# A change to a kernel

A Trainium2 kernel in raw Bass. Each change is traced through the code before it is run; then its result is given, and at the end why.

## The inputs

From the reference program:

~~~python
D_MODEL = 1024
BATCH = 1
SEQ = 128
DEPTH = 2
DEC_BATCH = 1
DEC_SEQ = 512
PAST_LEN = 128
GRID_W = 64
ATT_HEADS = 8
ATT_QK_DIM = 64
ATT_V_DIM = 2 * ATT_QK_DIM
ATT_QK_WIDTH = ATT_HEADS * 2 * ATT_QK_DIM
ATT_WIDTH = ATT_HEADS * ATT_V_DIM
ROPE_BASE = 10000.0
ROPE_AXIS_DIM = ATT_QK_DIM // 2
Q_BLOCK = 128
CONV_WIDTH = D_MODEL
CONV_K = 3
REC_HEADS = 8
REC_DK = 128
REC_DV = D_MODEL // REC_HEADS
REC_KW = REC_HEADS * REC_DK
REC_WIDTH = REC_HEADS * REC_DV
REC_CHUNK = 32
N_BRANCH = 3
PEER_HEADS = 8
PEER_N_KEYS = 128
PEER_N_EXPERTS = PEER_N_KEYS * PEER_N_KEYS
PEER_KEY_DIM = 256
PEER_HALF = PEER_KEY_DIM // 2
PEER_TOPK = 16
PEER_BLOCK = 128
LN_EPS = 1e-5
DEEPNORM_ALPHA = (2 * DEPTH) ** 0.25
DEEPNORM_BETA = (8 * DEPTH) ** -0.25
IN_SIZES = (ATT_QK_WIDTH, ATT_QK_WIDTH, ATT_WIDTH,
            CONV_WIDTH, CONV_WIDTH, CONV_WIDTH,
            REC_KW, REC_KW, REC_KW, REC_WIDTH, REC_WIDTH,
            N_BRANCH * D_MODEL)
W_IN_COLS = sum(IN_SIZES)
~~~

The reference program's inputs, by name, type and shape:

~~~text
x_prompt: float32 [1, 128, 1024]
x_sample: float32 [1, 512, 1024]
c: float32 [1, 1024]
cache_attn_k: float32 [1, 2, 128, 8, 128]
cache_attn_v: float32 [1, 2, 128, 8, 128]
state_hgrn: float32 [1, 2, 2, 8, 128, 128]
c_ctx: float32 [1024]
mod_w: float32 [2, 1024, 6144]
mod_b: float32 [2, 6144]
w_in: float32 [2, 1024, 14336]
attn_lambda: float32 [2, 4, 64]
attn_subln: float32 [2, 128]
conv_w: float32 [2, 3, 1024]
conv_b: float32 [2, 1024]
rec_lb: float32 [2, 2, 1024]
rec_norm: float32 [2, 128]
w_branch: float32 [2, 3, 1024, 1024]
w_out: float32 [2, 1024, 1024]
ln_g: float32 [2, 2, 1024]
ln_b: float32 [2, 2, 1024]
peer_wq: float32 [2, 1024, 2048]
peer_keys: float32 [2, 8, 2, 128, 128]
peer_u: float32 [2, 16384, 1024]
peer_v: float32 [2, 16384, 1024]
~~~

## The kernel

This version passes the check below. Parts that the changes do not touch are left out, as marked.

~~~python
import math
from contextlib import ExitStack, contextmanager
import numpy as np
import concourse.bass as bass
from concourse import mybir
F32 = mybir.dt.float32
F32R = mybir.dt.float32r
U32 = mybir.dt.uint32
ALU = mybir.AluOpType
ACT = mybir.ActivationFunctionType
AX = mybir.AxisListType
P = 128
D = 1024
KT = D // P
DEPTH = 2
LAT = 512
CTX = 128
TOK = LAT + CTX
NB = TOK // P
CHUNK = 512
HALF = CHUNK // 2
HEADS = 8
QK = 64
SCALE = QK ** -0.5
LEVELS = 7
# ... lines 26 to 31 left out
TINY = 2.0 ** -63
# ... lines 33 to 35 left out
class Steps:
    def __init__(self, eng, sem, base=0):
        self.eng, self.sem, self.base, self.n = eng, sem, base, 0
    def mark(self, ins):
        self.n += 1
        ins.then_inc(self.sem, 1)
        return self.base + self.n
    def __call__(self, ins):
        self.eng.wait_ge(self.sem, self.mark(ins))
@contextmanager
def stage(nc, *names):
    with ExitStack() as ctx:
        sems = [ctx.enter_context(nc.semaphore(n)) for n in names]
        nums = sorted(s.num for s in sems)
        starts = [n for n in nums if n - 1 not in nums]
        ends = [n + 1 for n in nums if n + 1 not in nums]
        with nc.Block(no_gpsimd_drain=True) as block:
            yield block, sems
        for a, b in zip(starts, ends):
            nc.all_engine_barrier(sems_to_clear=range(a, b))
class Job:
    def __init__(self, weights, act_split, channel_major, engine, evac):
        self.weights, self.act_split, self.channel_major = weights, act_split, channel_major
        self.engine, self.evac = engine, evac
# ... lines 60 to 64 left out
def low_part(nc, low, full, high):
    return nc.vector.tensor_tensor(low, full, high.bitcast(F32), ALU.subtract)
# ... lines 67 to 165 left out
        rows = ctx.enter_context(nc.sbuf_tensor("mod_rows_sb", [2, 6 * D], F32))
# ... lines 167 to 211 left out
    high, low = h_split
# ... lines 213 to 333 left out
        def sb(name, shape):
            return ctx.enter_context(nc.sbuf_tensor(name, shape, F32))
        q_t, k_t = sb("att_q", [P, HEADS, TOK]), sb("att_k", [P, HEADS, TOK])
# ... lines 337 to 351 left out
    UNITS = NB
    KEYS = LAT + CTX
    with ExitStack() as ctx:
        def sb(name, shape):
            return ctx.enter_context(nc.sbuf_tensor(name, shape, F32))
        room = ring[0][:].rearrange("p k n -> p (k n)")
        k_new, v_old, old = room[:, 0:D], room[:, D:2 * D], room[:, 2 * D:3 * D]
        cos, sin = room[:, 3 * D:3 * D + LAT], room[:, 3 * D + LAT:3 * D + 2 * LAT]
        kc = old.rearrange("p (h j) -> p h j", h=HEADS)
        rot = sb("att_rot", [P, P])
# ... lines 362 to 364 left out
        qs, ks = [sb(f"att_qs{j}", [P, TOK]) for j in range(2)], [sb(f"att_ks{j}", [P, KEYS + CTX]) for j in range(2)]
# ... lines 366 to 370 left out
        ps_s = ctx.enter_context(nc.psum_tensor("att_ps_s", [P, 2, 1024], F32))
        ps_t = ctx.enter_context(nc.psum_tensor("att_ps_t", [P, 1024], F32))
        ps_o = ctx.enter_context(nc.psum_tensor("att_ps_o", [P, 512], F32))
# ... lines 374 to 469 left out
                def exps(i, j, u):
                    n = UNITS * (2 * i + j) + u
                    k0, k1 = keys_of(u)
                    slot = (j + u) % 2
                    for m in range(2):
                        act.wait_ge(maxed, 2 * n + m + 1)
                        act.activation(prob[slot][:, m, 0:k1 - k0], ps_s[:, m, 0:k1 - k0], ACT.Exp,
                                       bias=mx[:, slot, m:m + 1], scale=SCALE,
                                       accum_out=rs[:, slot, m:m + 1]).then_inc(exped, 1)
                def body(i, j, more):
                    for u in range(UNITS):
                        k0, k1 = keys_of(u)
                        act.wait_ge(transposed, UNITS * (2 * i + j) + u + 1)
                        act.activation(prob_t[:, 0:k1 - k0], ps_t[:, 0:k1 - k0], ACT.Copy).then_inc(pt_ready, 1)
                        if more or u + 1 < UNITS:
                            exps(*following(i, j, u))
# ... lines 486 to 512 left out
                def body(i, j, more):
                    h = 2 * i + j
                    step = Steps(dve, dve_steps, STEPS_OF_HEAD * h + first.n)
                    for u in range(UNITS):
                        n = UNITS * h + u
                        k0, k1 = keys_of(u)
                        w, slot = k1 - k0, (j + u) % 2
                        pr, inv = prob[slot], ri[:, slot, :]
                        dve.wait_ge(exped, 2 * n + 4)
                        step(nc.vector.reciprocal(inv, rs[:, slot, :]))
                        step(nc.vector.tensor_scalar(inv[:, 1:2], inv[:, 1:2], neg_lam[:], None, ALU.mult))
                        step(nc.vector.tensor_scalar(pr[:, 1, 0:w], pr[:, 1, 0:w], inv[:, 1:2], None, ALU.mult))
                        nc.vector.scalar_tensor_tensor(pr[:, 0, 0:w], pr[:, 0, 0:w], inv[:, 0:1], pr[:, 1, 0:w], ALU.mult, ALU.add).then_inc(mixed, 1)
                        if more or u + 1 < UNITS:
                            maxima(step, *following(i, j, u))
                        if more and u < 2:
                            times_sine(h + 1, u)
                        dve.wait_ge(pv_done, n + 1 + 2 * UNITS)
                        if u == 0:
                            nc.vector.tensor_copy(k_new[:, bass.ds(h * P, P)], ps_o[:, P:2 * P]).then_inc(kn_done, 1)
                        nc.vector.tensor_copy(o_tok[:, u, bass.ds(h * P, P)], ps_o[:, 0:P]).then_inc(o_out, 1)
                    assert not more or step.n == STEPS_OF_HEAD, step.n
# ... lines 535 to 539 left out
def normalise(nc, name, o_tok, weight, factor):
    with ExitStack() as ctx:
        def sb(n, shape):
            return ctx.enter_context(nc.sbuf_tensor(f"{name}_{n}", shape, F32))
# ... lines 544 to 571 left out
def to_channel_major(nc, name, src_tok, dst_split, ident):
    high, low = dst_split
    with ExitStack() as ctx:
        psum = [ctx.enter_context(nc.psum_tensor(f"{name}_ps{i}", [P, D], F32)) for i in range(2)]
        with stage(nc, f"{name}_tp", f"{name}_high", f"{name}_low") as (block, (transposed, high_done, low_done)):
# ... lines 577 to 585 left out
            def _(act):
                for b in range(NB):
                    act.wait_ge(transposed, b + 1)
                    act.activation(high[:, :, b * P:(b + 1) * P], psum[b % 2][:].rearrange("p (k t) -> p k t", k=KT),
                                   ACT.Copy).then_inc(high_done, 1)
            @block.vector
            def _(dve):
                for b in range(NB):
                    cols = slice(b * P, (b + 1) * P)
                    dve.wait_ge(high_done, b + 1)
                    low_part(nc, low[:, :, cols], psum[b % 2][:].rearrange("p (k t) -> p k t", k=KT), high[:, :, cols]).then_inc(low_done, 1)
def split_activation(nc, name, src_t, dst_split):
    high, low = dst_split
    with stage(nc, f"{name}_high", f"{name}_low") as (block, (high_done, low_done)):
        @block.scalar
        def _(act):
            for k in range(KT):
                act.activation(high[:, k, :], src_t[:, k, :], ACT.Copy).then_inc(high_done, 1)
        @block.vector
        def _(dve):
            for k in range(KT):
                dve.wait_ge(high_done, k + 1)
                low_part(nc, low[:, k, :], src_t[:, k, :], high[:, k, :]).then_inc(low_done, 1)
def recurrent_branch(nc, l, T, h_split, q_t, o_tok, ring, ident):
    with ExitStack() as ctx:
        i_tok = ctx.enter_context(nc.sbuf_tensor("rec_i", [P, NB, D], F32))
# ... lines 612 to 621 left out
        with ExitStack() as inner:
            kk = inner.enter_context(nc.sbuf_tensor("rec_k", [P, NB, D], F32))
            for d, first in enumerate((RFF, RFB)):
                def sig(c):
                    def evac(eng, ps, m, step, half):
# ... lines 627 to 635 stand in the diff
            def evac(eng, ps, m, step, half):
                return nc.scalar.activation(gate[:, m, half_cols(c, half)], ps[:, 0:HALF], ACT.Silu)
            return evac
        projections(nc, "rg", [Job(w_in(T, l, RG + c), h_split, False, "scalar", gated(c)) for c in range(2)], ring)
        with stage(nc, "rg_mul") as (block, (multiplied,)):
            @block.vector
# ... lines 642 to 824 stand in the diff
        with stage(nc, "op_in") as (block, (loaded,)):
            @block.sync
            def _(sp):
                for cond in range(2):
                    sp.dma_start(gate[:, cond, :], mod_row(T, cond, 2)).then_inc(loaded, 16)
                sp.wait_ge(loaded, 32)
        def evac(c):
            def f(eng, ps, m, step, half):
                cols = half_cols(c, half)
# ... lines 834 to 837 left out
def residual_norm(nc, l, T, name, which, y_tok, x_tok, x_from, h_tok, gate_part, x_to):
    with ExitStack() as ctx:
        def sb(n, shape):
            return ctx.enter_context(nc.sbuf_tensor(f"{name}_{n}", shape, F32))
# ... lines 842 to 845 left out
        with stage(nc, f"{name}_in", f"{name}_dve", f"{name}_var", f"{name}_root", f"{name}_xd", f"{name}_out") as (
# ... lines 847 to 849 left out
            def _(sp):
                one = bass.ds(l, 1)
                sp.dma_start(gb[:, 0, :], T["ln_g"][one, which, :].to_broadcast([P, D])).then_inc(loaded, 16)
                sp.dma_start(gb[:, 1, :], T["ln_b"][one, which, :].to_broadcast([P, D])).then_inc(loaded, 16)
                if x_from is not None:
                    for b in range(NB):
                        sp.dma_start(x_tok[:, b, :], x_from(b)).then_inc(loaded, 16)
                if h_tok is not None:
                    for cond in range(2):
                        for j in range(2):
                            sp.dma_start(vec[:, cond, j, :], mod_row(T, cond, 3 + j)).then_inc(loaded, 16)
# ... lines 861 to 905 left out
def expert_scores(nc, l, T, q_t, scores):
    S = 2 * PH
    with ExitStack() as ctx:
        keys = ctx.enter_context(nc.sbuf_tensor("es_keys", [P, S, P], F32))
        psum = [ctx.enter_context(nc.psum_tensor(f"es_ps{i}", [P, S * P], F32)) for i in range(2)]
# ... lines 911 to 929 left out
def experts(nc, l, T, h_tok, y_tok, scores, ident, u_in, v_in, ring):
    units, pairs = NB * PH, PH // 2
    with ExitStack() as ctx:
        def sb(name, shape, dt=F32):
            return ctx.enter_context(nc.sbuf_tensor(name, shape, dt))
# ... lines 935 to 938 left out
        h_now, zero = sb("ex_h", [P, D]), sb("ex_zero", [P, 512])
# ... lines 940 to 943 left out
        total = [sb(f"ex_total{j}", [P, 1]) for j in range(2)]
        wgt = [sb(f"ex_w{j}", [P, TOPK]) for j in range(2)]
        diag = [sb(f"ex_diag{i}", [P, P]) for i in range(DIAGS)]
        index, centred = sb("ex_index", [P, units * TOPK], U32), sb("ex_centred", [P, units * TOPK])
        lists, top, top_i = sb("ex_lists", [P, 2, P]), sb("ex_top", [P, 2, TOPK]), sb("ex_topi", [P, 2, TOPK], U32)
# ... lines 949 to 955 left out
        with stage(nc, "ex_in", "ex_hnow", "ex_idx", "ex_udone", "ex_vdone", "ex_gelu", "ex_wgt", "ex_diagd", "ex_ydone", "ex_yout",
# ... lines 957 to 1060 left out
            def _(pe):
# ... lines 1062 to 1064 left out
                with pe.Fori(0, NB) as b:
# ... lines 1066 to 1068 left out
                    with pe.Fori(0, pairs) as i:
                        for j in range(2):
                            n = PH * b + 2 * i + j
                            for s in range(TOPK):
                                pe.wait_ge(v_in[s], (l * units + n) * 16 + 16)
                                pe.wait_ge(diag_ready, TOPK * n + s + 1)
                                for c in (0, 512):
                                    last = nc.tensor.matmul(ps_y[:, c:c + 512], diag[s % DIAGS][:], v_row[s][:, c:c + 512], start=False, stop=False)
                                last.then_inc(v_used, 1)
                    for c in (0, 512):
                        last = nc.tensor.matmul(ps_y[:, c:c + 512], zero[:, 0:P], zero[:], start=False, stop=True)
                    last.then_inc(y_done, 1)
# ... lines 1081 to 1083 left out
def copy_rows(nc, name, pairs):
    with stage(nc, f"{name}_done") as (block, (done,)):
        @block.sync
        def _(sp):
            for dst, src in pairs:
                sp.dma_start(dst, src).then_inc(done, 16)
            sp.wait_ge(done, 16 * len(pairs))
def trunk(nc, T, depth=DEPTH, stop=None):
    with ExitStack() as ctx:
        def sb(name, shape, dt=F32):
            return ctx.enter_context(nc.sbuf_tensor(name, shape, dt))
        def split_tensor(scope, name):
            return [scope.enter_context(nc.sbuf_tensor(f"{name}_{part}", [P, KT, TOK], F32R)) for part in ("high", "low")]
        ident = sb("ident", [P, P])
        main = sb("main", [P, KT, TOK])
        y_tok = main[:].rearrange("p k t -> p (k t)").rearrange("p (b n) -> p b n", b=NB)
        ring = [sb(f"ring{i}", [P, KT, CHUNK]) for i in range(2)]
# ... lines 1101 to 1107 stand in the diff
                h_split = split_tensor(mixer, "mixer_h")
                modulate_and_transpose(nc, T, rows, h_split, ident, 0)
                if stop == "mod": return
                with ExitStack() as branch:
                    o_tok = branch.enter_context(nc.sbuf_tensor("rec_o", [P, NB, D], F32))
                    recurrent_branch(nc, l, T, h_split, main, o_tok, ring, ident)
# ... lines 1114 to 1121 left out
                with ExitStack() as branch:
                    o_tok = branch.enter_context(nc.sbuf_tensor("att_o", [P, NB, D], F32))
# ... lines 1124 to 1135 left out
            with ExitStack() as peer:
                scores = peer.enter_context(nc.sbuf_tensor("scores", [P, NB, 2 * PH * P], F32))
                with ExitStack() as inner:
                    h_split = split_tensor(inner, "peer_h")
# ... lines 1140 to 1145 left out
                    q_t = inner.enter_context(nc.sbuf_tensor("peer_q", [P, 2 * PH, TOK], F32))
# ... lines 1147 to 1157 left out
def constants():
    eye = np.eye(P, dtype=np.float32)
    levels = np.zeros((2, P, LEVELS + 1, P), np.float32)
    mask = np.zeros((2, P, LEVELS + 1, P), np.float32)
    s, t = np.meshgrid(np.arange(P), np.arange(P), indexing="ij")
    for a in range(LEVELS):
        half = 1 << a
        mid = (t // (2 * half)) * (2 * half) + half
        levels[0, :, a, :] = np.where(t >= mid, (s >= mid) & (s <= t), (s > t) & (s < mid))
        mask[0, :, a, :] = (s // (2 * half) == t // (2 * half)) & (s < mid) & (t >= mid)
    levels[0, :, LEVELS, :] = s <= t
# ... lines 1169 to 1174 stand in the diff
    cos, sin = np.zeros((P, LAT), np.float32), np.zeros((P, LAT), np.float32)
    rot = np.zeros((P, P), np.float32)
    for c in range(P):
        axis, place = (c % QK) // half, c % half
        ang = (tok // GRID_W if axis == 0 else tok % GRID_W).astype(np.float32) * freqs[place % quarter]
        cos[c], sin[c] = np.cos(ang), np.sin(ang)
        if place < quarter:
            rot[c + quarter, c] = -1.0
        else:
# ... lines 1184 to 1190 stand in the diff
    }
def layouts(a):
    def chunks(w):
        *lead, d, n = w.shape
        w = w.reshape(*lead, KT, P, n // CHUNK, CHUNK)
        r = len(lead)
        return w.transpose(*range(r), r + 2, r + 1, r, r + 3)
    conv = np.concatenate([a["conv_w"], a["conv_b"][:, None, :]], axis=1)
    return {
# ... lines 1200 to 1202 left out
        "state": a["state_hgrn"][0].transpose(0, 1, 3, 2, 4).reshape(DEPTH, 2, P, D),
        "mod_w": chunks(a["mod_w"]), "mod_b": a["mod_b"], "w_in": chunks(a["w_in"]), "lam": a["attn_lambda"],
        "subln": a["attn_subln"], "conv": conv.reshape(DEPTH, 4, KT, P).transpose(0, 3, 2, 1), "rec_lb": a["rec_lb"],
        "rec_norm": a["rec_norm"], "w_branch": chunks(a["w_branch"]), "w_out": chunks(a["w_out"]), "ln_g": a["ln_g"],
        "ln_b": a["ln_b"], "peer_wq": chunks(a["peer_wq"]),
        "peer_keys": a["peer_keys"].reshape(DEPTH, 2 * PH, P, P).transpose(0, 3, 1, 2),
        "peer_u": a["peer_u"].reshape(DEPTH * EXPERTS, D), "peer_v": a["peer_v"].reshape(DEPTH * EXPERTS, D),
# ... lines 1210 to 1216 stand in the diff
    tensors.update({n: nc.dram_tensor(n, s, F32, kind="Internal").ap() for n, s in SCRATCH.items()})
    trunk(nc, tensors, depth, stop)
def kernel(**inputs):
    import concourse.bacc as bacc
    from concourse.bass_utils import run_bass_kernel_spmd
    arrays = layouts({k: np.asarray(v) for k, v in inputs.items()})
# ... lines 1223 to 1228 left out
    state = out["new_state"].reshape(DEPTH, 2, P, HEADS, P).transpose(0, 1, 3, 2, 4)
# ... lines 1230 to 1232 left out
~~~

## The check

Each version is built for the chip and then run in the instruction-level simulator with its race detector on. The run must end, and the outputs must be finite and agree with the reference within bounds. A version can fail by a data race, a semaphore race, a deadlock, NaN or inf, wrong values, a read of memory that it has not written, or a refusal by the build. The simulator fills memory that was never written with NaN and refuses most reads of bytes that still belong to an earlier tile. The race detector takes semaphore waits and drains, with what follows from them, as order. Queue order serves between TensorE's matmuls and transposes, except in the row-tile case below; on another engine it does not order a compute instruction's write after an earlier compute instruction's read, whatever the distance. It also counts as data races, when nothing orders them, two engines on one PSUM bank and 32-partition quadrant, reads included; two matmuls from different row tiles of one tiling mode into one bank and quadrant; and two Pool instructions in which different Q7 cores both read or both write the same 16 partitions, the cores being counted from each operand's start partition. A wait on an engine's compute instruction covers its earlier compute instructions. Most reads of SBUF or PSUM bytes last written under another tensor's name are refused, padding included.

## Change 1, to the kernel above

~~~diff
--- before.py
+++ after.py
@@ -627,9 +627,7 @@
                         return nc.scalar.activation(kk[:, m, half_cols(c, half)], ps[:, 0:HALF], ACT.Sigmoid)
                     return evac
                 projections(nc, f"rf{d}", [Job(w_in(T, l, first + c), h_split, False, "scalar", sig(c)) for c in range(2)], ring)
-                with nc.sbuf_tensor(f"rec_lf{d}", [P, NB, D], F32) as lf:
-                    forget_gates(nc, l, T, d, kk, lf, ring)
-                    scan(nc, l, T, d, q_t, i_tok, kk, lf, o_tok, ring, ident)
+                scan(nc, l, T, d, q_t, i_tok, kk, o_tok, ring, ident)
         normalise(nc, f"recn", o_tok, T["rec_norm"][bass.ds(l, 1), :], None)
         gate = i_tok
         def gated(c):
@@ -642,183 +640,317 @@
             def _(dve):
                 for b in range(NB):
                     nc.vector.tensor_tensor(o_tok[:, b, :], o_tok[:, b, :], gate[:, b, :], ALU.mult).then_inc(multiplied, 1)
-def forget_gates(nc, l, T, d, kk, lf, ring):
-    r = ring[0][:].rearrange("p k n -> p (k n)").rearrange("p (a n) -> p a n", a=4)
-    with ExitStack() as ctx:
-        sel = ctx.enter_context(nc.sbuf_tensor(f"fg{d}_sel", [P, DEPTH], F32))
-        with stage(nc, "fg_in", "fg_dve", "fg_cent", "fg_exp", "fg_f", "fg_ln") as (block, (loaded, dve_steps, centred, exped, f_ready, ln_done)):
+def prepare(nc, T, ident):
+    with ExitStack() as ctx:
+        def sb(name, shape):
+            return ctx.enter_context(nc.sbuf_tensor(name, shape, F32))
+        lb_in, rows = sb("lb_in", [2, DEPTH, D]), sb("lb_out", [2, DEPTH, 2, D])
+        top, total, sel = sb("lb_top", [2, 1, D]), sb("lb_total", [2, D]), sb("lb_sel", [2, DEPTH])
+        with stage(nc, "pre_in", "pre_lb", "pre_exp", "pre_dve", "pre_rows", "pre_out") as (
+                block, (copied, lb_loaded, exped, dve_steps, rows_done, lb_out)):
             @block.sync
             def _(sp):
-                sp.dma_start(sel[:], T["sel"]).then_inc(loaded, 16)
-                for j in range(DEPTH):
-                    sp.dma_start(r[:, j, :], T["rec_lb"][j, d:d + 1, :].to_broadcast([P, D])).then_inc(loaded, 16)
+                sp.dma_start(lb_in[:], T["rec_lb"].rearrange("j d n -> d j n")).then_inc(lb_loaded, 16)
+                sp.dma_start(sel[:], T["sel"][0:2, :]).then_inc(lb_loaded, 16)
+                for dst, src in ((T["x_rows"][0:LAT, :], T["x_sample"]), (T["x_rows"][LAT:TOK, :], T["x_prompt"]), (ident[:], T["ident"])):
+                    sp.dma_start(dst, src).then_inc(copied, 16)
+                sp.wait_ge(rows_done, 1)
+                sp.dma_start(T["lb_rows"].rearrange("d l a n -> d (l a n)"), rows[:].rearrange("p l a n -> p (l a n)")).then_inc(lb_out, 16)
+                sp.wait_ge(lb_out, 16)
+                sp.wait_ge(copied, 48)
             @block.scalar
             def _(act):
-                act.wait_ge(centred, 1)
-                act.activation(r[:, 0:2, :], r[:, 0:2, :], ACT.Exp).then_inc(exped, 1)
-                for b in range(NB):
-                    act.wait_ge(f_ready, b + 1)
-                    act.activation(lf[:, b, :], lf[:, b, :], ACT.Ln).then_inc(ln_done, 1)
+                act.wait_ge(dve_steps, 2)
+                act.activation(lb_in[:], lb_in[:], ACT.Exp).then_inc(exped, 1)
             @block.vector
             def _(dve):
                 step = Steps(dve, dve_steps)
-                dve.wait_ge(loaded, 16 * 3)
-                step(nc.vector.tensor_tensor(r[:, 2, :], r[:, 0, :], r[:, 1, :], ALU.max))
-                nc.vector.tensor_tensor(r[:, 0:2, :], r[:, 0:2, :], r[:, 2:3, :].to_broadcast([P, 2, D]), ALU.subtract).then_inc(centred, 1)
+                dve.wait_ge(lb_loaded, 32)
+                step(nc.vector.tensor_tensor(top[:, 0, :], lb_in[:, 0, :], lb_in[:, 1, :], ALU.max))
+                step(nc.vector.tensor_tensor(lb_in[:], lb_in[:], top[:].to_broadcast([2, DEPTH, D]), ALU.subtract))
                 dve.wait_ge(exped, 1)
-                step(nc.vector.tensor_tensor(r[:, 2, :], r[:, 0, :], r[:, 1, :], ALU.add))
-                step(nc.vector.reciprocal(r[:, 2, :], r[:, 2, :]))
-                step(nc.vector.tensor_tensor(r[:, 1, :], r[:, 1, :], r[:, 2, :], ALU.mult))
-                step(nc.vector.tensor_scalar(r[:, 1, :], r[:, 1, :], sel[:, bass.ds(l, 1)], None, ALU.mult))
-                step(nc.vector.tensor_scalar(r[:, 0, :], r[:, 1, :], -1.0, 1.0, ALU.mult, ALU.add))
-                for b in range(NB):
-                    step(nc.vector.tensor_tensor(lf[:, b, :], kk[:, b, :], r[:, 0, :], ALU.mult))
-                    step(nc.vector.tensor_tensor(lf[:, b, :], lf[:, b, :], r[:, 1, :], ALU.add))
-                    step(nc.vector.tensor_scalar(kk[:, b, :], lf[:, b, :], -1.0, 1.0, ALU.mult, ALU.add))
-                    nc.vector.tensor_scalar(lf[:, b, :], lf[:, b, :], TINY, None, ALU.max).then_inc(f_ready, 1)
-def scan(nc, l, T, d, q_t, i_tok, kk, lf, o_tok, ring, ident):
-    units = NB * HEADS
+                step(nc.vector.tensor_tensor(total[:], lb_in[:, 0, :], lb_in[:, 1, :], ALU.add))
+                step(nc.vector.reciprocal(total[:], total[:]))
+                step(nc.vector.tensor_tensor(total[:], lb_in[:, 1, :], total[:], ALU.mult))
+                for j in range(DEPTH):
+                    step(nc.vector.tensor_scalar(rows[:, j, 0, :], total[:], sel[:, j:j + 1], None, ALU.mult))
+                    last = nc.vector.tensor_scalar(rows[:, j, 1, :], rows[:, j, 0, :], -1.0, 1.0, ALU.mult, ALU.add)
+                last.then_inc(rows_done, 1)
+def scan(nc, l, T, d, q_t, i_tok, kk, o_tok, ring, ident):
+    blocks = list(range(NB)) if d == 0 else list(range(NB - 1, -1, -1))
+    UNITS = NB * HEADS
+    SUB, COMPS = 32, 6
+    CW = COMPS * SUB
+    CTX_BLOCK = NB - 1
     edge = P - 1 if d == 0 else 0
-    with ExitStack() as ctx:
-        def sb(name, shape):
-            return ctx.enter_context(nc.sbuf_tensor(f"scan{d}_{name}", shape, F32))
-        levels, suffix, mask = sb("levels", [P, LEVELS + 1, P]), sb("suffix", [P, P]), sb("mask", [P, LEVELS + 1, P])
-        state = sb("state", [P, 2, D])
+    upper, lower = (1, 0) if d == 0 else (0, 1)
+    with ExitStack() as ctx:
+        def sb(name, shape, dt=F32):
+            return ctx.enter_context(nc.sbuf_tensor(f"scan{d}_{name}", shape, dt))
+        levels, suffix = sb("levels", [P, (LEVELS + 1) * P], F32R), sb("suffix", [P, P], F32R)
+        cmask, bmask = sb("cmask", [P, CW]), sb("bmask", [P, P // SUB, SUB])
+        state, state_ctx = sb("state", [P, D]), sb("statec", [P, D])
         room = [r[:].rearrange("p k n -> p (k n)") for r in ring]
         def carve(j, at, n):
             return room[j][:, at * P:(at + n) * P]
         expd = [carve(j, 0, 8) for j in range(2)]
-        xq = [carve(j, 8, 8) for j in range(2)]
-        xk = [carve(j, 16, 7) for j in range(2)]
-        k_tr = [carve(j, 23, 1) for j in range(2)]
-        masked_w = [carve(j, 24, 8) for j in range(2)]
-        lfs = [sb(f"lfs{j}", [P, P]) for j in range(2)]
-        ks = [sb(f"ks{j}", [P, P]) for j in range(2)]
-        rest = [sb(f"rest{j}", [P, P]) for j in range(2)]
-        k_dec = [sb(f"kdec{j}", [P, P]) for j in range(2)]
+        xk = [carve(j, 8, 7) for j in range(2)]
+        xq = [carve(j, 15, 8) for j in range(2)]
+        lb, olb = carve(0, 23, 8), carve(1, 23, 8)
+        lf = sb("lf", [P, D])
+        lf_high, lf_low = ([sb(f"{n}{j}", [P, D], F32R) for j in range(2)] for n in ("lfh", "lfl"))
+        k_dec, k_tr = ([sb(f"{n}{j}", [P, D]) for j in range(2)] for n in ("kdec", "ktr"))
+        part, summed, spread = sb("part", [P, CW]), sb("summed", [P, SUB]), sb("spread", [P, P])
         weights = [sb(f"w{j}", [P, P]) for j in range(2)]
-        ps_d = ctx.enter_context(nc.psum_tensor(f"scan{d}_ps_d", [P, 1024], F32))
-        ps_r = ctx.enter_context(nc.psum_tensor(f"scan{d}_ps_r", [P, 512], F32))
-        ps_a = ctx.enter_context(nc.psum_tensor(f"scan{d}_ps_a", [P, 1024], F32))
-        ps_o = ctx.enter_context(nc.psum_tensor(f"scan{d}_ps_o", [P, 512], F32))
-        ps_s = ctx.enter_context(nc.psum_tensor(f"scan{d}_ps_s", [P, 512], F32))
-        def where(i, j):
-            b = i // 4 if d == 0 else NB - 1 - i // 4
-            return b, b // (NB - 1), (i % 4) * 2 + j
-        def blk(t, b, h):
-            return t[:, bass.ds(b, 1), bass.ds(h * P, P)].rearrange("p a n -> p (a n)")
-        def over_units(eng, body):
-            with eng.Fori(0, units // 2 - 1) as i:
-                body(i, 0, True)
-                body(i, 1, True)
-            body(units // 2 - 1, 0, False)
-            body(units // 2 - 1, 1, False)
-        with stage(nc, "sc_in", "sc_copied", "sc_s1", "sc_exped", "sc_xk", "sc_xq", "sc_a", "sc_masked",
-                   "sc_as", "sc_o", "sc_unit", "sc_out") as (block, sems):
-            loaded, staged, spans, exped, xk_done, xq_done, a_done, masked, w_done, o_done, unit_done, s_out = sems
+        decay = sb("decay", [P, 4])
+        zero = sb("zero", [P, P])
+        ps_d = [ctx.enter_context(nc.psum_tensor(f"scan{d}_ps_d{j}", [P, 1024], F32)) for j in range(2)]
+        ps_a = [ctx.enter_context(nc.psum_tensor(f"scan{d}_ps_a{j}", [P, 512], F32)) for j in range(2)]
+        ps_o = [ctx.enter_context(nc.psum_tensor(f"scan{d}_ps_o{j}", [P, 512], F32)) for j in range(2)]
+        def cols(t, h, n=1):
+            return t[:, h * P:(h + n) * P]
+        def where(n):
+            return blocks[n // HEADS], n % HEADS
+        def span_item(n):
+            return 10 * (n // HEADS) + 2 + n % HEADS
+        with stage(nc, "sc_in", "sc_cast", "sc_f", "sc_fready", "sc_ln", "sc_high", "sc_low", "sc_span", "sc_exped", "sc_kdec",
+                   "sc_xk", "sc_xq", "sc_a", "sc_w", "sc_o", "sc_state", "sc_oout", "sc_dve", "sc_zero", "sc_out") as (block, sems):
+            (loaded, cast, f_sums, f_ready, ln_done, high_done, low_done, spans, exped, kdec_done,
+             xk_done, xq_done, a_done, w_done, o_done, s_done, o_out, dve_steps, zeroed, s_out) = sems
             @block.sync
             def _(sp):
                 one = bass.ds(l, 1)
-                sp.dma_start(levels[:], T["levels"][d]).then_inc(loaded, 16)
-                sp.dma_start(suffix[:], T["suffix"][d]).then_inc(loaded, 16)
-                sp.dma_start(mask[:], T["mask"][d]).then_inc(loaded, 16)
-                sp.dma_start(state[:, 0, :], T["state"][one, d].rearrange("a p n -> (a p) n")).then_inc(loaded, 16)
-                sp.wait_ge(unit_done, 2 + units)
-                sp.dma_start(T["new_state"][one, d].rearrange("a p n -> (a p) n"), state[:, 1, :]).then_inc(s_out, 16)
+                sp.dma_start(lb, T["lb_rows"][d, one, 0, :].to_broadcast([P, D])).then_inc(loaded, 16)
+                sp.dma_start(olb, T["lb_rows"][d, one, 1, :].to_broadcast([P, D])).then_inc(loaded, 16)
+                sp.dma_start(xq[0], T["levels"][d].rearrange("p a t -> p (a t)")).then_inc(loaded, 16)
+                sp.dma_start(cols(xq[1], 0), T["suffix"][d]).then_inc(loaded, 16)
+                sp.dma_start(cmask[:], T["cmask"][d]).then_inc(loaded, 16)
+                sp.dma_start(bmask[:], T["bmask"]).then_inc(loaded, 16)
+                sp.dma_start(state[:], T["state"][one, d].rearrange("a p n -> (a p) n")).then_inc(loaded, 16)
+                sp.wait_ge(s_done, (blocks.index(CTX_BLOCK) + 1) * HEADS)
+                sp.dma_start(T["new_state"][one, d].rearrange("a p n -> (a p) n"), state_ctx[:]).then_inc(s_out, 16)
                 sp.wait_ge(s_out, 16)
             @block.gpsimd
             def _(pool):
-                nc.gpsimd.memset(state[:, 1, :], 0.0).then_inc(staged, 1)
-                def stage_in(i, j):
-                    b, _, h = where(i, j)
-                    pool.wait_ge(spans, 2 * i + j + 1)
-                    nc.gpsimd.tensor_copy(lfs[j][:], blk(lf, b, h)).then_inc(staged, 1)
-                    nc.gpsimd.tensor_copy(ks[j][:], blk(kk, b, h)).then_inc(staged, 1)
-                def body(i, j, more):
-                    b, _, h = where(i, j)
-                    pool.wait_ge(exped, 6 * i + 3 * j + 4)
-                    pool.wait_ge(unit_done, 2 * i + j + 1)
-                    q = q_t[:, bass.ds(h, 1), bass.ds(b * P, P)].to_broadcast([P, LEVELS + 1, P])
-                    nc.gpsimd.tensor_tensor(xq[j].rearrange("p (a t) -> p a t", t=P), expd[j].rearrange("p (a t) -> p a t", t=P),
+                steps = Steps(pool, f_sums)
+                def forget(bi):
+                    b = blocks[bi]
+                    if bi:
+                        pool.wait_ge(low_done, bi)
+                    steps(nc.gpsimd.tensor_tensor(lf[:], kk[:, b, :], olb, ALU.mult))
+                    steps.mark(nc.gpsimd.tensor_tensor(lf[:], lf[:], lb, ALU.add))
+                def queries(n):
+                    b, h = where(n)
+                    pool.wait_ge(exped, span_item(n) + 1)
+                    if n >= 2:
+                        pool.wait_ge(o_done, n - 1)
+                    q = q_t[:, h:h + 1, b * P:(b + 1) * P].to_broadcast([P, LEVELS + 1, P])
+                    nc.gpsimd.tensor_tensor(xq[n % 2].rearrange("p (a t) -> p a t", t=P), expd[n % 2].rearrange("p (a t) -> p a t", t=P),
                                             q, ALU.mult).then_inc(xq_done, 1)
-                    if more:
-                        stage_in(i + 1, j)
-                stage_in(0, 0)
-                stage_in(0, 1)
-                over_units(pool, body)
+                nc.gpsimd.memset(zero[:], 0.0).then_inc(zeroed, 1)
+                pool.wait_ge(loaded, 16 * 7)
+                forget(0)
+                for n in range(UNITS):
+                    if n < 2:
+                        pool.wait_ge(cast, 2)
+                    queries(n)
+                    if n % HEADS == 0 and n + HEADS < UNITS:
+                        forget(n // HEADS + 1)
             @block.tensor
             def _(pe):
-                def span_sums(i, j):
-                    pe.wait_ge(staged, 4 * i + 2 * j + 3)
-                    pe.wait_ge(exped, 6 * i + 3 * j + 1)
-                    for c in range(2):
-                        nc.tensor.matmul(ps_d[:, c * 512:(c + 1) * 512], lfs[j][:],
-                                         levels[:, 4 * c:4 * c + 4, :].rearrange("p a t -> p (a t)"), start=True, stop=True)
-                    nc.tensor.matmul(ps_r[:, 0:P], suffix[:], lfs[j][:], start=True, stop=True)
-                    nc.tensor.transpose(ps_r[:, P:2 * P], ks[j][:], ident[:]).then_inc(spans, 1)
-                def body(i, j, more):
-                    b, req, h = where(i, j)
-                    pe.wait_ge(xk_done, 4 * i + 2 * j + 1)
-                    pe.wait_ge(xq_done, 2 * i + j + 1)
-                    pe.wait_ge(w_done, 2 * i + j + 1)
-                    for a in range(LEVELS):
-                        nc.tensor.matmul(ps_a[:, a * P:(a + 1) * P], xk[j][:, a * P:(a + 1) * P], xq[j][:, a * P:(a + 1) * P],
-                                         start=True, stop=True)
-                    nc.tensor.matmul(ps_a[:, LEVELS * P:], k_tr[j],
-                                     q_t[:, bass.ds(h, 1), bass.ds(b * P, P)].rearrange("p a t -> p (a t)"),
-                                     start=True, stop=True).then_inc(a_done, 1)
-                    if more:
-                        span_sums(i + 1, j)
-                    pe.wait_ge(w_done, 2 * i + j + 2)
-                    pe.wait_ge(xk_done, 4 * i + 2 * j + 2)
-                    pe.wait_ge(unit_done, 2 * i + j + 2)
-                    nc.tensor.matmul(ps_o[:, 0:P], weights[j][:], blk(i_tok, b, h), start=True, stop=False)
-                    nc.tensor.matmul(ps_o[:, 0:P], xq[j][:, LEVELS * P:], blk(state, req, h), start=False, stop=True)
-                    nc.tensor.matmul(ps_s[:, 0:P], k_dec[j][:], blk(i_tok, b, h), start=True, stop=True).then_inc(o_done, 1)
-                pe.sem_inc(spans, 2)
-                pe.wait_ge(loaded, 64)
-                span_sums(0, 0)
-                span_sums(0, 1)
-                over_units(pe, body)
+                def rest_sums(bi):
+                    x = 10 * bi
+                    pe.wait_ge(low_done, bi + 1)
+                    if x >= 2:
+                        pe.wait_ge(exped, x - 1)
+                    for c in (0, 512):
+                        for m, lfp in enumerate((lf_high, lf_low)):
+                            last = nc.tensor.matmul(ps_d[x % 2][:, c:c + 512], suffix[:], lfp[bi % 2][:, c:c + 512], start=m == 0, stop=m == 1)
+                    last.then_inc(spans, 1)
+                def keys_turned(bi):
+                    x = 10 * bi + 1
+                    if x >= 2:
+                        pe.wait_ge(exped, x - 1)
+                    for h in range(HEADS):
+                        last = nc.tensor.transpose(cols(ps_d[x % 2], h), cols(kk[:, blocks[bi], :], h), ident[:])
+                    last.then_inc(spans, 1)
+                def span_sums(n):
+                    b, h = where(n)
+                    x, j = span_item(n), n // HEADS % 2
+                    pe.wait_ge(exped, x - 1)
+                    for c in (0, 512):
+                        for m, lfp in enumerate((lf_high, lf_low)):
+                            last = nc.tensor.matmul(ps_d[x % 2][:, c:c + 512], cols(lfp[j], h), levels[:, c:c + 512], start=m == 0, stop=m == 1)
+                    last.then_inc(spans, 1)
+                def ahead(n):
+                    if n < UNITS:
+                        if n % HEADS == 0:
+                            rest_sums(n // HEADS)
+                            keys_turned(n // HEADS)
+                        span_sums(n)
+                def pairs(n):
+                    b, h = where(n)
+                    j, a_ps = n % 2, ps_a[n % 2]
+                    pe.wait_ge(xk_done, n + 1)
+                    pe.wait_ge(xq_done, n + 1)
+                    if n >= 2:
+                        pe.wait_ge(w_done, n - 1)
+                    def piece(at, width, lhs, lhs_at, rhs, rhs_at, s):
+                        return nc.tensor.matmul(a_ps[SUB * s:SUB * (s + 1), at:at + width], lhs[:, lhs_at:lhs_at + SUB],
+                                                rhs[:, rhs_at:rhs_at + width], start=True, stop=True)
+                    for s in range(P // SUB):
+                        for a in range(COMPS - 1):
+                            piece(a * SUB, SUB, xk[j], a * P + s * SUB, xq[j], a * P + s * SUB, s)
+                        piece((COMPS - 1) * SUB, SUB, k_tr[n // HEADS % 2], h * P + s * SUB, q_t[:, h, :], b * P + s * SUB, s)
+                    for s in (lower, 2 + lower):
+                        t = s - lower + upper
+                        piece(CW + t * SUB, SUB, xk[j], 5 * P + s * SUB, xq[j], 5 * P + t * SUB, s)
+                    for s in (2 * lower, 2 * lower + 1):
+                        last = piece(CW + 2 * upper * SUB, 2 * SUB, xk[j], 6 * P + s * SUB, xq[j], 6 * P + 2 * upper * SUB, s)
+                    last.then_inc(a_done, 1)
+                def outputs(n):
+                    b, h = where(n)
+                    o, s = (ps_o[n // 2 % 2][:, at:at + P] for at in (n % 2 * 2 * P, n % 2 * 2 * P + P))
+                    pe.wait_ge(w_done, n + 1)
+                    pe.wait_ge(kdec_done, n // HEADS + 1)
+                    if n >= 4 and n % 2 == 0:
+                        pe.wait_ge(o_out, n // 2 - 1)
+                        pe.wait_ge(s_done, n - 2)
+                    values = cols(i_tok[:, b, :], h)
+                    latent = b != CTX_BLOCK
+                    nc.tensor.matmul(o, weights[n % 2][:], values, start=True, stop=not latent)
+                    if latent:
+                        if n >= HEADS:
+                            pe.wait_ge(s_done, n - HEADS + 1)
+                        nc.tensor.matmul(o, cols(xq[n % 2], LEVELS), cols(state, h), start=False, stop=True)
+                    nc.tensor.matmul(s, cols(k_dec[n // HEADS % 2], h), values, start=True, stop=True).then_inc(o_done, 1)
+                pe.wait_ge(loaded, 16 * 7)
+                pe.wait_ge(zeroed, 1)
+                for j in range(2):
+                    nc.tensor.matmul(ps_a[j][:, CW:CW + P], zero[:], zero[:], start=True, stop=True)
+                pe.wait_ge(cast, 2)
+                ahead(0)
+                ahead(1)
+                for n in range(UNITS):
+                    pairs(n)
+                    ahead(n + 2)
+                    if n:
+                        outputs(n - 1)
+                outputs(UNITS - 1)
             @block.scalar
             def _(act):
-                act.sem_inc(exped, 1)
-                def body(i, j, more):
-                    act.wait_ge(spans, 2 * i + j + 3)
-                    act.wait_ge(unit_done, 2 * i + j + 1)
-                    act.activation(expd[j], ps_d[:], ACT.Exp).then_inc(exped, 1)
-                    act.activation(rest[j][:], ps_r[:, 0:P], ACT.Exp).then_inc(exped, 1)
-                    act.activation(k_tr[j], ps_r[:, P:2 * P], ACT.Copy).then_inc(exped, 1)
-                over_units(act, body)
+                def logs(bi):
+                    act.wait_ge(f_ready, bi + 1)
+                    act.activation(lf[:], lf[:], ACT.Ln).then_inc(ln_done, 1)
+                    act.wait_ge(ln_done, bi + 1)
+                    if bi >= 2:
+                        act.wait_ge(spans, 10 * (bi - 1))
+                    act.activation(lf_high[bi % 2][:], lf[:], ACT.Copy).then_inc(high_done, 1)
+                def rests(bi):
+                    x = 10 * bi
+                    act.wait_ge(spans, x + 1)
+                    if bi >= 2:
+                        act.wait_ge(o_done, HEADS * (bi - 1))
+                    act.activation(k_dec[bi % 2][:], ps_d[x % 2][:], ACT.Exp).then_inc(exped, 1)
+                def keys(bi):
+                    x = 10 * bi + 1
+                    act.wait_ge(spans, x + 1)
+                    if bi >= 2:
+                        act.wait_ge(a_done, HEADS * (bi - 1))
+                    act.activation(k_tr[bi % 2][:], ps_d[x % 2][:], ACT.Copy).then_inc(exped, 1)
+                def exps(n):
+                    x = span_item(n)
+                    act.wait_ge(spans, x + 1)
+                    if n >= 2:
+                        act.wait_ge(xk_done, n - 1)
+                        act.wait_ge(xq_done, n - 1)
+                    act.activation(expd[n % 2], ps_d[x % 2][:], ACT.Exp).then_inc(exped, 1)
+                def keep(p):
+                    b, h = where(2 * p)
+                    act.wait_ge(o_done, 2 * p + 2)
+                    act.activation(cols(o_tok[:, b, :], h, 2).rearrange("p (u v) -> p u v", u=2),
+                                   ps_o[p % 2][:].rearrange("p (u v) -> p u v", u=2)[:, :, 0:P], ACT.Copy).then_inc(o_out, 1)
+                nc.scalar.preload_act_table_set("natural_log_exp_and_others")
+                act.wait_ge(loaded, 16 * 7)
+                act.activation(levels[:], xq[0], ACT.Copy).then_inc(cast, 1)
+                act.activation(suffix[:], cols(xq[1], 0), ACT.Copy).then_inc(cast, 1)
+                logs(0)
+                for n in range(UNITS):
+                    if n % HEADS == 0:
+                        rests(n // HEADS)
+                        keys(n // HEADS)
+                    exps(n)
+                    if n % HEADS == 5 and n + HEADS < UNITS:
+                        logs(n // HEADS + 1)
+                    if d == 0 and n >= 4 and n % 2 == 0:
+                        keep(n // 2 - 2)
+                if d == 0:
+                    keep(UNITS // 2 - 2)
+                    keep(UNITS // 2 - 1)
             @block.vector
             def _(dve):
-                def keys(i, j):
-                    b, _, h = where(i, j)
-                    dve.wait_ge(exped, 6 * i + 3 * j + 4)
-                    nc.vector.tensor_tensor(xk[j].rearrange("p (a t) -> p a t", t=P), expd[j][:, 0:LEVELS * P].rearrange("p (a t) -> p a t", t=P),
-                                            k_tr[j].unsqueeze(1).to_broadcast([P, LEVELS, P]), ALU.mult).then_inc(xk_done, 1)
-                    nc.vector.tensor_tensor(k_dec[j][:], blk(kk, b, h), rest[j][:], ALU.mult).then_inc(xk_done, 1)
-                def body(i, j, more):
-                    b, req, h = where(i, j)
-                    dve.wait_ge(a_done, 2 * i + j + 1)
-                    nc.vector.tensor_tensor(masked_w[j], ps_a[:], mask[:].rearrange("p a t -> p (a t)"), ALU.mult).then_inc(masked, 1)
-                    dve.wait_ge(masked, 2 * i + j + 1)
-                    nc.vector.tensor_reduce(weights[j][:], masked_w[j].rearrange("p (a t) -> p t a", t=P), AX.X, ALU.add).then_inc(w_done, 1)
-                    if more or j == 0:
-                        keys(i + j, 1 - j)
-                    dve.wait_ge(o_done, 2 * i + j + 1)
-                    if d == 0:
-                        nc.vector.tensor_copy(blk(o_tok, b, h), ps_o[:, 0:P])
+                step = Steps(dve, dve_steps)
+                V = nc.vector
+                def complement(bi):
+                    dve.wait_ge(f_sums, 2 * bi + 2)
+                    V.tensor_scalar(kk[:, blocks[bi], :], lf[:], -1.0, 1.0, ALU.mult, ALU.add)
+                    V.tensor_scalar(lf[:], lf[:], TINY, None, ALU.max).then_inc(f_ready, 1)
+                def low(bi):
+                    dve.wait_ge(high_done, bi + 1)
+                    low_part(nc, lf_low[bi % 2][:], lf[:], lf_high[bi % 2][:]).then_inc(low_done, 1)
+                def decayed(bi):
+                    dve.wait_ge(exped, 10 * bi + 1)
+                    V.tensor_tensor(k_dec[bi % 2][:], k_dec[bi % 2][:], kk[:, blocks[bi], :], ALU.mult).then_inc(kdec_done, 1)
+                def keys(n):
+                    b, h = where(n)
+                    j = n % 2
+                    dve.wait_ge(exped, span_item(n) + 1)
+                    if n >= 2:
+                        dve.wait_ge(a_done, n - 1)
+                    V.tensor_copy(decay[:, n % 4:n % 4 + 1], expd[j][:, LEVELS * P + edge:LEVELS * P + edge + 1])
+                    V.tensor_tensor(xk[j].rearrange("p (a t) -> p a t", t=P), expd[j][:, 0:LEVELS * P].rearrange("p (a t) -> p a t", t=P),
+                                    cols(k_tr[n // HEADS % 2], h).unsqueeze(1).to_broadcast([P, LEVELS, P]), ALU.mult).then_inc(xk_done, 1)
+                def assemble(n):
+                    a_ps = ps_a[n % 2]
+                    dve.wait_ge(a_done, n + 1)
+                    step(V.tensor_tensor(part[:], a_ps[:, 0:CW], cmask[:], ALU.mult))
+                    step(V.tensor_reduce(summed[:], part[:].rearrange("p (a c) -> p c a", a=COMPS), AX.X, ALU.add))
+                    step(V.tensor_tensor(spread[:].rearrange("p (s c) -> p s c", c=SUB), summed[:].unsqueeze(1).to_broadcast([P, P // SUB, SUB]),
+                                         bmask[:], ALU.mult))
+                    if n >= 2:
+                        dve.wait_ge(o_done, n - 1)
+                    V.tensor_tensor(weights[n % 2][:], spread[:], a_ps[:, CW:CW + P], ALU.add).then_inc(w_done, 1)
+                def carry(n):
+                    b, h = where(n)
+                    s = ps_o[n // 2 % 2][:, n % 2 * 2 * P + P:n % 2 * 2 * P + 2 * P]
+                    dve.wait_ge(o_done, n + 1)
+                    if b == CTX_BLOCK:
+                        V.tensor_copy(cols(state_ctx, h), s).then_inc(s_done, 1)
                     else:
-                        nc.vector.tensor_tensor(blk(o_tok, b, h), blk(o_tok, b, h), ps_o[:, 0:P], ALU.add)
-                    nc.vector.scalar_tensor_tensor(blk(state, req, h), blk(state, req, h), expd[j][:, LEVELS * P + edge:LEVELS * P + edge + 1],
-                                                   ps_s[:, 0:P], ALU.mult, ALU.add).then_inc(unit_done, 1)
-                dve.sem_inc(unit_done, 2)
-                dve.sem_inc(w_done, 1)
-                dve.wait_ge(loaded, 64)
-                dve.wait_ge(staged, 1)
-                keys(0, 0)
-                over_units(dve, body)
+                        dve.wait_ge(xk_done, n + 1)
+                        V.scalar_tensor_tensor(cols(state, h), cols(state, h), decay[:, n % 4:n % 4 + 1], s, ALU.mult, ALU.add).then_inc(s_done, 1)
+                    if d == 1 and n % 2 == 1:
+                        o = cols(o_tok[:, b, :], h - 1, 2).rearrange("p (u v) -> p u v", u=2)
+                        V.tensor_tensor(o, o, ps_o[n // 2 % 2][:].rearrange("p (u v) -> p u v", u=2)[:, :, 0:P], ALU.add).then_inc(o_out, 1)
+                dve.wait_ge(loaded, 16 * 7)
+                complement(0)
+                low(0)
+                decayed(0)
+                keys(0)
+                for n in range(UNITS):
+                    if n + 1 < UNITS:
+                        keys(n + 1)
+                    assemble(n)
+                    more = n // HEADS + 1 < NB
+                    if more and n % HEADS == 2:
+                        complement(n // HEADS + 1)
+                    if more and n % HEADS == 6:
+                        low(n // HEADS + 1)
+                    if n:
+                        carry(n - 1)
+                    if more and n % HEADS == 7:
+                        decayed(n // HEADS + 1)
+                carry(UNITS - 1)
 def output_projection(nc, l, T, merged_split, y_tok, ring):
     with ExitStack() as ctx:
         gate = ctx.enter_context(nc.sbuf_tensor("op_gate", [P, 2, D], F32))
@@ -1101,7 +1233,7 @@
         u_in = [ctx.enter_context(nc.semaphore(f"u_in{s}")) for s in range(TOPK // 2)]
         v_in = [ctx.enter_context(nc.semaphore(f"v_in{s}")) for s in range(TOPK)]
         rows = token_rows(T["x_rows"])
-        copy_rows(nc, "start", [(T["x_rows"][0:LAT, :], T["x_sample"]), (T["x_rows"][LAT:TOK, :], T["x_prompt"]), (ident[:], T["ident"])])
+        prepare(nc, T, ident)
         with nc.Fori(0, depth) as l:
             modulation(nc, l, T, ring)
             with ExitStack() as mixer:
@@ -1169,6 +1301,11 @@
     mask[0, :, LEVELS, :] = s == t
     suffix = np.stack([s > t, s < t]).astype(np.float32)
     levels[1], mask[1] = levels[0, ::-1, :, ::-1], mask[0, ::-1, :, ::-1]
+    cmask = np.zeros((2, P, 6, 32), np.float32)
+    for p in range(P):
+        at = p // 32 * 32
+        cmask[:, p] = mask[:, p, [0, 1, 2, 3, 4, LEVELS], at:at + 32]
+    bmask = (s // 32 == t // 32).astype(np.float32)
     half, quarter = QK // 2, QK // 4
     freqs = (10000.0 ** (-np.arange(0, half, 2, dtype=np.float32) / np.float32(half))).astype(np.float32)
     tok = np.arange(LAT)
@@ -1184,7 +1321,7 @@
             rot[c - quarter, c] = 1.0
     ones = np.ones((P, 1), np.float32)
     return {
-        "ident": eye, "levels": levels, "suffix": suffix, "mask": mask, "cos": cos, "sin": sin, "rot": rot,
+        "ident": eye, "levels": levels, "suffix": suffix, "cmask": cmask.reshape(2, P, 192), "bmask": bmask.reshape(P, 4, 32), "cos": cos, "sin": sin, "rot": rot,
         "lam0": ones * np.array(LAM_INIT, np.float32), "sel": ones * np.arange(DEPTH, dtype=np.float32),
         "lam_keep": np.stack([ones * np.float32(1.0 - x) for x in LAM_INIT]),
         "iota": ones * np.arange(TOPK, dtype=np.float32), "base": ones * (EXPERTS * np.arange(DEPTH, dtype=np.float32)),
@@ -1210,7 +1347,7 @@
     }
 OUTPUTS = {"y_prompt": (CTX, D), "y_sample": (LAT, D), "new_k": (DEPTH, CTX, D), "new_v": (DEPTH, CTX, D),
            "new_state": (DEPTH, 2, P, D)}
-SCRATCH = {"x_rows": (TOK, D), "h_rows": (TOK, D), "mod_rows": (2, 6 * D)}
+SCRATCH = {"x_rows": (TOK, D), "h_rows": (TOK, D), "mod_rows": (2, 6 * D), "lb_rows": (2, DEPTH, 2, D)}
 def build(nc, arrays, depth=DEPTH, stop=None):
     tensors = {n: nc.dram_tensor(f"in_{n}", a.shape, F32, kind="ExternalInput").ap() for n, a in arrays.items()}
     tensors.update({n: nc.dram_tensor(f"out_{n}", s, F32, kind="ExternalOutput").ap() for n, s in OUTPUTS.items()})
~~~

### Trace

1. The hunks in order.
 - `recurrent_branch`: drops `rec_lf{d}` and `forget_gates`; `scan` loses its `lf` argument.
 - `prepare` (new): tiles `lb_in`, `rows`, `top`, `total`, `sel` on 2 partitions; six semaphores; writes DRAM `x_rows`, `lb_rows` and SBUF `ident`.
 - `scan` (rewritten, unrolled over 40 units): one `lf` [P, D]; `lf_high`, `lf_low`, `k_dec`, `k_tr` doubled; `ring` carved anew; PSUM `ps_d` 2×2 banks, `ps_a` 2×1, `ps_o` 2×1; twenty semaphores. The forget-gate arithmetic moves into Pool `forget`, DVE `complement` and ACT `logs`.
 - `trunk`: `prepare` replaces `copy_rows`.
 - `constants`: `cmask` and `bmask` replace `mask`.
 - `SCRATCH`: adds `lb_rows` (2, DEPTH, 2, D).

2. Does it fit? PSUM takes 4+2+2 = 8 banks of 8, and `ps_a` uses `CW + P` = 320 of 512 columns. The carving ends at block 23+8 = 31 of 32.
 SBUF bytes per partition outside the scan: `ident` 512, `main` 20480, `ring` 32768, `h_split` 40960, `rec_o`, `rec_i`, `rec_k` 61440, together 156160.
 In the scan: `levels` 4096, `suffix` 512, `cmask` 768, `bmask` 512, two states 8192, `lf` 4096, `lfh`/`lfl` 16384, `kdec`/`ktr` 16384, `part` 768, `summed` 128, `spread` 512, `weights` 1024, `decay` 16, `zero` 512, together 53904.
 The total is 210064. The Trainium skill, "SBUF — State Buffer", gives about 208 KiB usable, so about 2,800 bytes remain. Lines 612 to 621 are left out and are not counted.

3. `prepare`. DVE waits `lb_loaded` 32, the full count of two DMAs. ACT waits `dve_steps` 2, the subtract, before its in-place Exp. DVE waits `exped` 1 before the sum. Each `rows[:, j, 0, :]` is stepped before it is read. The unmarked write of `rows[:, 0, 1, :]` is covered by `rows_done` on the later DVE instruction. The values are softmax entry 1 times `sel[j]` and its complement, the same formula the removed block computed. `wait_ge(lb_out, 16)` and `wait_ge(copied, 48)` finish the stage, so every access here is ordered.

4. Start of `scan`, d = 0. All four compute engines wait `loaded` 112 for seven DMAs. ACT copies `xq[0]` into `levels` and `cols(xq[1], 0)` into `suffix`. Pool overwrites `xq` only after `pool.wait_ge(cast, 2)`. The columns `CW:CW+P` of `ps_a` are first written by the zero matmul, after `zeroed` 1. Pool `forget(0)` steps its multiply (`f_sums` 1) and marks its add (`f_sums` 2), which leaves `lf` fully written.

5. The waits of the removed `forget_gates`. It had `step(nc.vector.tensor_scalar(kk[:, b, :], lf[:, b, :], -1.0, 1.0, ...))`, a wait between the read of `lf` and the in-place max. The new `complement(0)` runs:
 `dve.wait_ge(f_sums, 2 * bi + 2)`
 `V.tensor_scalar(kk[:, blocks[bi], :], lf[:], -1.0, 1.0, ALU.mult, ALU.add)`
 `V.tensor_scalar(lf[:], lf[:], TINY, None, ALU.max).then_inc(f_ready, 1)`
 Is the write of `lf` in the third line ordered after the read in the second? The second line carries no increment and is not wrapped in `step`. No wait or drain stands between the two. The check states that on an engine other than TensorE queue order does not order a write after an earlier read, whatever the distance. All 1024 columns of `lf` are read and then written unordered. These are the first two DVE instructions of the first scan, and the pair recurs for every block: a data race on every schedule.

6. The bank of `ps_o`. Units 0 and 1 share `ps_o[0]`, columns 0:256 and 256:512, one 2 KiB bank on all partitions. DVE trip n = 1 runs `keys(2)`, `assemble(1)` (`w_done` 2), then `carry(0)`, which waits only `o_done` 1 and `xk_done` 1 and reads columns 128:256. PE `outputs(1)` waits `w_done` 2 and `kdec_done` 1. Its `s_done` waits need `n >= 4 and n % 2 == 0` or `n >= HEADS`, and neither holds. It writes columns 256:512 of that bank with nothing ordering it against `carry(0)`. The Trainium skill, "PSUM — Partial Sum Buffer", says that disjoint columns of one bank and quadrant still collide between two engines. This is a second race, later than step 5.

7. `keep` against `carry`, d = 0. ACT `keep(0)` waits `o_done` 2 and reads `ps_o[0]`. DVE `carry(1)` waits the same `o_done` 2 and reads columns 384:512. ACT has also waited `xk_done` 3 in `exps(4)`, from `keys(2)`, which comes before `carry(1)` on DVE. Two engines read one bank unordered, a third conflict.

8. `ps_d` parity. Items run 0 (rest), 1 (keys), 2 to 9 (spans), then 10 and 11. The writer of item x waits `exped` x−1, which is the ACT read of item x−2 in the same tensor. For x = 2 that is 1, for x = 10 it is 9, and for the last, x = 49, it is 48. ACT waits `spans` x+1 before each read. The reuse is held.

9. Other reuse.
 - `xq[n % 2]`: `queries(n)` waits `o_done` n−1, covering `outputs(n−2)`.
 - `xk`: `a_done` n−1 guards it.
 - `ps_a`: `pairs(n)` waits `w_done` n−1.
 - `decay` slot n % 4: `carry(n−4)` reads it in DVE trip n−3, the `step` waits in `assemble(n−2)` cover that read, and `keys(n)` writes in trip n−1.
 - `lf` for the next block: `forget(1)` waits `low_done` 1, which follows `high_done` 1.

10. Can the waits cycle at the block change? PE trip 6 runs `pairs(6)` and then `ahead(8)`, which needs `low_done` 2. DVE trip 6 runs `assemble(6)`, needing `a_done` 7 and `o_done` 5, both already issued. It then runs `low(1)`, needing `high_done` 2 from `logs(1)` at ACT n = 5, fed by `complement(1)` at DVE trip 2. `outputs(4)` needs `o_out` 1 from `keep(0)`, which follows `exps(4)`, whose spans came in PE trip 2. `outputs(8)` needs `kdec_done` 2 from DVE trip 7. On the last trip `keep(18)`, `keep(19)` and `carry(39)` follow `outputs(39)`. SP waits `s_done` 40 for d = 0 and 8 for d = 1. Each wait is reachable.

11. Operands. The `piece` outputs start at partitions 0, 32, 64 and 96, the column positions that the Trainium skill, "TensorE: Matmul & The Clock Gate", allows. All contract over 128 partitions, so they share one row tile. Pool touches SBUF only. Each DVE instruction has at most one PSUM input. `preload_act_table_set` is defined outside the printed lines and is not judged.

12. Weighing. The space total fits by about 2,800 bytes on the printed allocations, and no printed operand is illegal, so the build is expected to go through. `prepare` is ordered. The first fault met is the unordered write after read on `lf` in `complement(0)`, certain on every schedule. The bank conflicts on `ps_o` in steps 6 and 7 come after it and are of the same class. The forecast is a data race.

Verdict before the run: it fails with a data race (chance of passing: 3 in 100).

### Result

The version failed with a data race.

~~~text
PsumBankConflict: PSUM bank conflict (core 0): PE WRITE(scan0_ps_o0) and the earlier DVE READ(scan0_ps_o0) both use PSUM bank 6, partitions 0-31, and nothing orders them: the earlier instruction is DVE instruction #90 and engine PE is only synchronized with DVE instructions through #89.
Prior Instruction I-4360 : DVE TensorScalarPtr wait:S[sc_xk]>=1 out=[dt.float32@scan0_state_set:[[1024, 128], [1, 128]]] in=[dt.float32@scan0_state_set:[[1024, 128], [1, 128]], dt.float32@scan0_decay_set:[[4, 128], [1, 1]], dt.float32@scan0_ps_o0_set+128:[[512, 128], [1, 128]]] op0=AluOpType.mult reverse0=False op1=AluOpType.add reverse1=False apply_transpose=False is_tensor_scalar_addr=False is_scalar_tensor_tensor=True is_tensor_tensor_scan=False negate_second_output=False  update:S[sc_state]++1
Current Instruction I-2444 :  PE Matmult wait:S[sc_kdec]>=1 out=[dt.float32@scan0_ps_o0_set+256:[[512, 128], [1, 128]]] in=[dt.float32@rec_i_set+128:[[5120, 128], [1, 128]], dt.float32@scan0_w1_set:[[128, 128], [1, 128]]] start_tensor_calc=True stop_tensor_calc=False tile_size=(128, 128) tile_position=(0, 0) 
~~~

## Trying a fix

Step 6 found this: I-4360 is `carry(0)` reading `scan0_ps_o0` from column 128, DVE #90; I-2444 is `outputs(1)` writing from column 256, with PE synchronized only through #89. Odd units must await the previous carry. Steps 7 and 5 name two further unordered pairs, mended too.

~~~diff
--- before.py
+++ after.py
@@ -817,4 +817,6 @@
                         pe.wait_ge(o_out, n // 2 - 1)
                         pe.wait_ge(s_done, n - 2)
+                    if n % 2:
+                        pe.wait_ge(s_done, n)
                     values = cols(i_tok[:, b, :], h)
                     latent = b != CTX_BLOCK
@@ -869,4 +871,5 @@
                     b, h = where(2 * p)
                     act.wait_ge(o_done, 2 * p + 2)
+                    act.wait_ge(s_done, 2 * p + 2)
                     act.activation(cols(o_tok[:, b, :], h, 2).rearrange("p (u v) -> p u v", u=2),
                                    ps_o[p % 2][:].rearrange("p (u v) -> p u v", u=2)[:, :, 0:P], ACT.Copy).then_inc(o_out, 1)
@@ -894,5 +897,5 @@
                 def complement(bi):
                     dve.wait_ge(f_sums, 2 * bi + 2)
-                    V.tensor_scalar(kk[:, blocks[bi], :], lf[:], -1.0, 1.0, ALU.mult, ALU.add)
+                    step(V.tensor_scalar(kk[:, blocks[bi], :], lf[:], -1.0, 1.0, ALU.mult, ALU.add))
                     V.tensor_scalar(lf[:], lf[:], TINY, None, ALU.max).then_inc(f_ready, 1)
                 def low(bi):
~~~

For odd n, `s_done` n means `carry(n - 1)` has read the shared bank; `keep(p)` now follows both carries, and `step` separates the read of `lf` from its overwrite. The new risk is a cycle, but `carry(n - 1)` needs only `outputs(n - 1)` and DVE work through trip n, and `keep(p)` needs `carry(2p + 1)`, whose spans precede it. No space is added. A numerical fault hidden so far remains possible, so passing is likely but not certain. Chance of passing: 85 in 100.

The patched version passed the check.

The run confirms that the three added orders together pass; the patched version was not run on a chip. No run tested any of them alone, so the `step` in `complement` is not proven necessary to the check. The patch cures the bank conflict and keeps the packing and `keep`. It gives up the overlap of an odd unit's `outputs(n)` with `carry(n - 1)`, and that of `keep(p)` with `carry(2p + 1)`.

## Why change 1 failed

The deciding rule stands in the check and in the Trainium skill, "PSUM — Partial Sum Buffer": two engines must be kept apart by bank and 32-partition quadrant, reads included. Before the change `pe.wait_ge(unit_done, 2 * i + j + 2)` held back each write of `ps_o`. A chip would be harmed too when the two accesses overlap: the same page reports a collision error and mostly wrong read data.

The trace in hindsight. The trace ranked another cause first, although step 6 held the reported pair. Step 12's "The first fault met is the unordered write after read on `lf`" is false, and step 5's "a data race on every schedule" is not borne out: the failing run went past `complement(0)` unreported and stopped at the bank conflict. That sits badly with the check's stated write-after-read rule, and the printed lines do not explain it; the pass settles nothing here, because the patch orders this pair as well. Step 7's conflict follows from the code, but no run reported it. Step 10 is wrong that `keep(18)` follows `outputs(39)`: before the patch it waits for `o_done` 38, which `outputs(37)` gives; the wait is reachable all the same. Step 2's 210064 bytes recount correctly but omit left-out lines; the build settles that doubt and the `preload_act_table_set` one in step 11.

To carry over. When a change packs consecutive units into column ranges of one PSUM bank, run the first two units by hand. Check that every two accesses by different engines to the bank in a shared 32-partition quadrant are ordered, directly or through other waits, two reads included. Ordering the bank's reuse a round later is not enough.
